# A change to a kernel

A Trainium2 kernel in raw Bass. Each change is traced through the code before it is run; then its result is given, and at the end why.

## The inputs

From the reference program:

~~~python
D_MODEL = 1024
BATCH = 1
SEQ = 512
DEPTH = 1
GRID_W = 64
CTX_LEN = 256
NORM_EPS = 1e-6
N_MOD = 6
NA_HEADS = 16
NA_HEAD_DIM = 64
NA_WIDTH = NA_HEADS * NA_HEAD_DIM
NA_KH = 8
NA_KW = 16
ROPE_BASE = 10000.0
SSD_WIDTH = 2 * D_MODEL
SSD_HEAD_DIM = 64
SSD_HEADS = SSD_WIDTH // SSD_HEAD_DIM
SSD_GROUPS = 4
SSD_STATE = 128
SSD_CONV = 5
SSD_CHUNK = 128
SSD_XBC = SSD_WIDTH + 2 * SSD_GROUPS * SSD_STATE
N_EXPERTS = 16
EXPERT_FF = 2048
EC_CAPACITY_FACTOR = 2
IN_COLS = 3 * NA_WIDTH + SSD_WIDTH + SSD_XBC + 2 * SSD_HEADS + 2 * D_MODEL
DEPTH_2 = 2
HEAD_DIM = 64
N_HEADS = D_MODEL // HEAD_DIM
N_HEADS_A = N_HEADS // 4
N_HEADS_B = N_HEADS // 4
N_HEADS_C = N_HEADS - N_HEADS_A - N_HEADS_B
WIDTH_A = N_HEADS_A * HEAD_DIM
WIDTH_B = N_HEADS_B * HEAD_DIM
WIDTH_C = N_HEADS_C * HEAD_DIM
DIFF_DIM = HEAD_DIM // 2
ROPE_THETA = 500000.0
ROPE_FRACTION = 4
Q_BLOCK = 128
MOBA_BLOCK = 256
MOBA_TOPK = 3
MOBA_Q_CHUNK = 32
SW_BLOCK = 128
CONV_WIDTH = 3
EPS = 1e-6
def setup_inputs(seed=0):
    out = dict(first_inputs(seed))
    for name, value in second_inputs(seed + 1).items():
        if name != "x":
            out[name + "_2"] = value
    return out
def setup_inputs(seed=0):
    import zlib
    import numpy as np
    out = dict(_drawn_inputs(seed))
    spreads = {}
    factors = {'norm_post_ffn': 7.358,
     'na_rpb': 8.0,
     'ssd_d_skip': 3.347,
     'g_mix_2': 3.477,
     'lambda_k1_2': 4.677,
     'lambda_q2_2': 3.232,
     'lambda_k2_2': 3.15,
     'g_diff_2': 5.768,
     'g_ffn_2': 3.087,
     'conv_b_2': 5.911,
     'g_final_2': 2.839}
    for name, (base, spread) in spreads.items():
        noise = np.random.default_rng([zlib.crc32(name.encode()), seed]).standard_normal(out[name].shape)
        drawn = base * np.exp(spread * noise) if base else spread * noise
        out[name] = jnp.asarray(drawn.astype(out[name].dtype))
    for name, factor in factors.items():
        out[name] = (out[name] * factor).astype(out[name].dtype)
    return out
~~~

## The kernel

This version passes the check below. Parts that the changes do not touch are left out, as marked.

~~~python
import itertools
import math
import numpy as np
import concourse.bass as bass
from concourse import mybir
from contextlib import ExitStack
F32 = mybir.dt.float32
I32 = mybir.dt.int32
ALU = mybir.AluOpType
ACT = mybir.ActivationFunctionType
AX = mybir.AxisListType
EPS = 1e-6
# ... lines 13 to 18 left out
    parts, at, n = [], {}, 0
# ... lines 20 to 22 left out
        at[name] = (n, n + a.shape[1])
# ... lines 24 to 26 left out
        at[group] = (sum(b - a for g, (a, b) in at.items() if len(g) == 1), n)
# ... lines 28 to 64 left out
        self.at, self.count, self.final = {}, {}, False
    def restart(self):
        self.count, self.final = {}, True
    def up(self, sem, *keys, by=1):
        v = self.count.get(id(sem), 0) + by
        self.count[id(sem)] = v
        for k in keys:
            assert self.at.setdefault(k, (sem, v)) == (sem, v), k
        return sem, by
    def now(self, sem, back=0):
        return sem, max(self.count.get(id(sem), 1) - back, 1)
# ... lines 76 to 92 left out
        self.n, self.taken, self.user, self.held = 0, {}, {}, set()
    def take(self, key, among=None):
        free = [k for k in among or range(len(self.bufs)) if k not in self.held]
        k = min(free, key=lambda k: self.taken.get(k, k - 100))
        self.n += 1
        before, self.taken[k], self.user[k], self.place[key] = self.user.get(k), self.n, key, k
        return self.bufs[k], before
    def hold(self, *keys):
        self.held.update(self.place[key] for key in keys)
    def let(self, *keys):
        for key in keys:
# ... lines 104 to 106 left out
    def of(self, key):
        return self.bufs[self.place.get(key, 0)]
# ... lines 109 to 139 left out
def build(nc, A, out):
    ctx = ExitStack()
    with ctx:
        arena = ctx.enter_context(nc.sbuf_tensor("arena", [128, 53200], F32))
        psum = ctx.enter_context(nc.psum_tensor("psum", [128, 4096], F32))
        sems = {}
        def S(name):
            if name not in sems:
                sems[name] = ctx.enter_context(nc.semaphore(name))
            return sems[name]
        M = Marks()
        up, at, now, mark = M.up, M.get, M.now, M.mark
# ... lines 152 to 157 left out
        def rep(ap, n):
            return ap.unsqueeze(1).to_broadcast([ap.shape[0], n, ap.shape[1]])
# ... lines 160 to 174 left out
        def con(name):
            return cplace[name]
        consts = place(at_["a"][1])
        csrc = con_load("a", consts)
        ident, ones, sel = con("ident"), con("ones"), con("sel")
        NW = 5
# ... lines 181 to 187 left out
        BASE = top[0]
# ... lines 189 to 193 left out
        PS = Pool([psum[:, 512 * i:512 * i + 512] for i in range(8)])
        PALL, PA, PG = list(range(8)), [3, 4, 5, 6, 7], [0, 1, 2]
# ... lines 196 to 201 left out
        slots = list(range(NW))
        def sp_block(sp, key, nk, n, src):
            buf, before = W.take(key, slots)
            if before:
                sp.wait_ge(*at("wfree", before))
            sp.dma_start(r3(buf[:, 0:nk * n], n), src).then_inc(*up(S(f"w_in{W.place[key]}"), ("wfull", key), by=16))
        def sp_cols(sp, nm, src, rows, c0, n, r0=0):
# ... lines 209 to 216 left out
        def open_bank(pe, key, pool):
            bank, before = PS.take(key, pool)
            if before:
                pe.wait_ge(*at("free", before))
            return bank
        def shaped(bank, l, r):
            return bank[0:math.prod(l.shape[1:]), 0:math.prod(r.shape[1:])]
        def pe_gemm(pe, nm, nkt, n, outs, stat, mov, pool, done):
            step = WSLOT // n
            for idx, i in enumerate(outs):
                b = open_bank(pe, (nm, i), pool)
                for kt in range(nkt):
                    if idx == 0 and kt % step == 0:
                        pe.wait_ge(*at("wfull", (nm, kt // step)))
                    w = wt(nm, kt, n)
                    l, r = stat(i, kt, w), mov(i, kt, w)
                    mm = pe.matmul(shaped(b, l, r), l, r, start=kt == 0, stop=kt == nkt - 1)
# ... lines 234 to 236 left out
                    if keys:
                        mm.then_inc(*up(S(done), *keys))
                yield
        def pe_turn(pe, key, pool, tiles, done):
            b = open_bank(pe, key, pool)
            for c, x in enumerate(tiles):
                k, m = x.shape[0], x.shape[1]
                t = pe.transpose(b[0:m, c * k:(c + 1) * k], x, ident[0:k, 0:k])
            t.then_inc(*up(S(done), ("full", key)))
# ... lines 246 to 287 left out
        rm, rx = small[:, 224:228], small[:, 228:232]
        ym, yx = small[:, 232:236], small[:, 236:240]
# ... lines 290 to 297 left out
        def dve_branch_root(dve, nm, i):
            dve_root(dve, ("ms", nm, 1, i), col(msum[0], i), col(msum[1], i), col(ym, i), ("ym", nm, i), col(rm, i), ("rm", nm, i))
        HALF = [slice(0, 512), slice(512, 1024)]
# ... lines 301 to 306 left out
        def act_tile_sums(act, nm, X, i, junk, halves=(0, 1)):
            for h in halves:
                act.wait_ge(*at("X", nm, i, h))
# ... lines 310 to 316 left out
        def dve_tile_rows(dve, nm, X, i, xn):
            dve_tile_root(dve, nm, i)
            dve.tensor_scalar(xn[:, i, 0:512], X[:, i, 0:512], rx[:, i:i + 1], None, ALU.mult).then_inc(*up(S("dve_xn"), ("xn", nm, i, 0)))
        def act_tile_rows(act, nm, X, i, xn):
            act.wait_ge(*at("rx", nm, i))
            act.activation(xn[:, i, 512:1024], X[:, i, 512:1024], ACT.Copy, bias=0.0, scale=rx[:, i:i + 1]).then_inc(*up(S("act_xn"), ("xn", nm, i, 1)))
        def pe_tile_turn(pe, nm, i, xn, pools):
            for h in range(2):
# ... lines 325 to 329 left out
                t.then_inc(*up(S("pe_turn"), ("full", key)))
# ... lines 331 to 353 left out
        HT = r3(sb(BASE, 6144), 768)
# ... lines 355 to 380 left out
        def pe_ada_product(pe, chunk, half):
            a = ("ada", chunk, half)
            b = open_bank(pe, a, PALL)
            for kt in range(8):
                if kt % 4 == 0:
                    pe.wait_ge(*at("wfull", (a, kt // 4)))
                g = kt % 3
                mm = pe.matmul(b[32 * g:32 * g + 32, :], cv3[:, kt, :], wt(a, kt, 512), start=kt < 3, stop=kt > 4)
                if kt % 4 == 3:
                    mm.then_inc(*up(S("pe_ada"), ("wfree", (a, kt // 4)), ("full", a) if kt == 7 else ("half", a)))
# ... lines 391 to 394 left out
        def pe_ada_cols(pe, chunk, half, r):
            b = open_bank(pe, ("cols", chunk, half), PALL)
            pe.wait_ge(*at("ada_r", ("ada", chunk, half)))
            for i in range(4):
                mm = pe.matmul(b[:, 2 * i:2 * i + 2], r[0:96, i * 128:(i + 1) * 128], sel[0:96, :], start=True, stop=True)
            mm.then_inc(*up(S("pe_ada"), ("full", ("cols", chunk, half))))
# ... lines 401 to 650 left out
        def pe_conv(pe, nm, i, pool):
            for part, a, z in ((1, 0, 512), (2, 512, 768)):
                b = open_bank(pe, (nm, i, part), pool)
                for kt in range(8):
                    if i == 0 and part == 1 and kt % 4 == 0:
                        pe.wait_ge(*at("wfull", (nm, kt // 4)))
                    if nm == "BF" and i == 0:
                        pe.wait_ge(*at("HT", *(("x", kt) if part == 1 else ("c", kt // 2))))
                    mm = pe.matmul(b[:, 0:z - a], wt(nm, kt, 512)[:, i * 128:(i + 1) * 128], HT[:, kt, a:z], start=kt == 0, stop=kt == 7)
# ... lines 660 to 662 left out
                mm.then_inc(*up(S("pe_conv"), *keys))
# ... lines 664 to 739 left out
        def pe_dt(pe):
            b = open_bank(pe, "dt", PALL)
            pe.wait_ge(*at("wfull", ("dt", 0)))
            w = r3(W.of(("dt", 0))[:, 0:512], 64)
            for i in range(6):
                for kt in range(8):
                    mm = pe.matmul(b[:, i * 64:(i + 1) * 64], HT[:, kt, i * 128:(i + 1) * 128], w[:, kt, :], start=kt == 0, stop=kt == 7)
            mm.then_inc(*up(S("pe_dt"), ("full", "dt"), ("wfree", ("dt", 0))))
# ... lines 748 to 753 left out
            pe.matmul(b[:, 192:384], con("uge"), a3[:, :, 32:64], start=True, stop=True).then_inc(*up(S("pe_dt"), ("full", "ac")))
            b = open_bank(pe, "atot", PALL)
            pe.matmul(b[:, 0:384], ones, d1, start=True, stop=True).then_inc(*up(S("pe_dt"), ("full", "atot")))
# ... lines 757 to 779 left out
        def dve_dt(dve):
# ... lines 781 to 784 left out
            dve.tensor_tensor(r3(dt, 64), r3(PS.of("dt")[:, 0:384], 64), rep(dtb, 6), ALU.add).then_inc(*up(v, ("free", "dt")))
# ... lines 786 to 803 left out
            dve.tensor_tensor(r3(d1, 64), r3(dt, 64), rep(nA, 6), ALU.mult).then_inc(*up(v, ("a",)))
# ... lines 805 to 808 left out
            dve.tensor_copy(ac3[:, :, 32:64], r3(b[:, 192:384], 32)).then_inc(*up(v, ("free", "ac"), ("ac",)))
# ... lines 810 to 814 left out
            dve.tensor_tensor(early, con("uge"), ident, ALU.subtract).then_inc(*up(v))
# ... lines 816 to 966 left out
        def pe_second(pe, g, n, pool):
# ... lines 968 to 975 left out
            for h in range(4):
                hh = 4 * hq + h
                mm = pe.matmul(y[:, hh * 64:hh * 64 + 64], r3(rows_of(n_of(g, n), 0), 128)[:, h, :], xs2[g % 2][:, c, hh * 64:hh * 64 + 64], start=True, stop=True)
            mm.then_inc(*up(S("pe_y"), ("yd", g, c, hq)))
# ... lines 980 to 1122 left out
        def dve_first(dve, g, n):
# ... lines 1124 to 1140 left out
            dve.copy_predicated(r3(rows_of(k, 0), 128), rep(early.bitcast(I32), 4), r3(rows_of(k, 1), 128)).then_inc(*up(S("dve_sel"), ("sel", g, n)))
# ... lines 1142 to 1180 left out
        def pool_first(pool, g, n):
# ... lines 1182 to 1184 left out
            pool.tensor_tensor(e, e, rep(CBB[c % 2], 4), ALU.mult).then_inc(*up(S("pool_M"), ("M", g, n)))
# ... lines 1186 to 1228 left out
        def pe_att_2(pe, J, pool):
            def scores(i, u):
                for c, (a, z) in enumerate(u.rows):
                    b = open_bank(pe, ("s2", J.id, i, c), pool)
# ... lines 1233 to 1237 left out
            def turn(i, u):
                for c, h in u.turns:
                    key = ("t2", J.id, i, c)
                    b = open_bank(pe, key, pool)
# ... lines 1242 to 1245 left out
            def values(i, u):
# ... lines 1247 to 1249 left out
                b = open_bank(pe, ("o2", J.id, p), pool)
# ... lines 1251 to 1259 left out
                for n, (dst, lhs, rhs) in enumerate(steps):
                    for h in range(2):
                        mm = pe.matmul(dst(b[64 * h:64 * h + 64, :]), lhs(h), rhs(h), start=n == 0, stop=n == len(steps) - 1)
                mm.then_inc(*up(S("pe_value"), ("full", ("o2", J.id, p))))
            def means(i, u):
                if u.last and u.two:
                    b = open_bank(pe, ("hm", J.id, u.pair), PG)
# ... lines 1267 to 1273 left out
        def act_att_2(act, J):
# ... lines 1275 to 1288 left out
            def outs(i, u):
# ... lines 1290 to 1295 left out
                elif u.last and p % 2:
# ... lines 1297 to 1383 left out
        def pe_rope_proj(pe, nm, i, src, key, pool):
            b = open_bank(pe, (key, "raw"), pool)
            if i == 0:
                pe.wait_ge(*at("wfull", (nm, 0)))
            for kt in range(8):
                mm = pe.matmul(b, wt(nm, kt, 256)[:, i * 128:(i + 1) * 128], src[:, kt, 0:512], start=kt == 0, stop=kt == 7)
            return mm
# ... lines 1391 to 1398 left out
        def dve_rope(dve, key, tmp, sin, half, dests, before=()):
# ... lines 1400 to 1437 left out
        mix = r3(sb(o + 4096, 2048), 1024)
# ... lines 1439 to 1444 left out
        nacos, nasin, near, edge = con("nacos"), con("nasin"), con("near"), con("edge")
# ... lines 1446 to 1452 left out
        class Near:
# ... lines 1454 to 1476 left out
            def values(self, u):
                V = nv2[u.n // 2]
                left = lambda j: lambda h: V[:, j, 64 * (4 * (u.n % 2) + 2 * u.r + h):64 * (4 * (u.n % 2) + 2 * u.r + h) + 64]
                pt = lambda a, n: lambda h: sb(PT1[h] + a, n)
                steps = [(lambda b: b, left(4 + e), pt(1024 + 512 * e, 512)) for e in range(2)]
                for g in (3, 2, 1):
                    q0 = 3 - g
                    steps.append((lambda b, q0=q0: b[:, 128 * q0:128 * q0 + 256], left(g),
                                  lambda h, q0=q0: r3(sb(PT1[h] + 128 * q0, 1280), 640)[:, :, 0:128]))
                steps.append((lambda b: b[:, 384:512], left(0), pt(384, 128)))
                steps.append((lambda b: b[:, 0:128], left(0), pt(512, 128)))
# ... lines 1488 to 1495 left out
            def pool_tables(self, pool, i):
                if i % 4 == 3 and i < 31:
                    pool_near_edge(pool, i // 4 + 1)
                elif i % 4 == 0 and i:
# ... lines 1500 to 1523 left out
        def pool_near_mid(pool, p):
            for c in range(2):
                if p:
                    pool.wait_ge(*at("max2", "na", 4 * p - 1, c))
                for e in range(2):
                    keys = [("near_tab", p, c, 1)] if e else []
                    pool.tensor_tensor(r3(ntab[c][1][:, 128 * e:128 * e + 128], 16), r3(braw[c], 32)[:, :, 16 * e:16 * e + 16],
                                       rep(near[:, 16 * e:16 * e + 16], 8), ALU.add).then_inc(*up(S("pool_near"), *keys))
# ... lines 1532 to 1538 left out
        def pe_na_qk(pe, n, pool):
            for r in range(4):
                nm, i = ("qk"[r // 2], n), r % 2
                mm = pe_rope_proj(pe, nm, i, HT, ("na", n, r), pool)
                mm.then_inc(*up(S("pe_qk"), ("full", (("na", n, r), "raw")), *([("wfree", (nm, 0))] if r == 1 else [])))
                if r > 1:
                    b = open_bank(pe, ("kc", n, i), pool)
                    for kt in range(8):
                        mm = pe.matmul(b[:, 0:256], wt(nm, kt, 256)[:, i * 128:(i + 1) * 128], HT[:, kt, 512:768], start=kt == 0, stop=kt == 7)
                    mm.then_inc(*up(S("pe_qk"), ("full", ("kc", n, i)), *([("wfree", (nm, 0))] if r == 3 else [])))
# ... lines 1549 to 1572 left out
        def wait_all(e, keys):
            for k in keys:
                e.wait_ge(*at(*k))
# ... lines 1576 to 1605 left out
        def dve_na_qk(dve, n, after=None):
# ... lines 1607 to 1609 left out
            for r in range(4):
                if r:
                    dve_na_rope(dve, n, r - 1)
                elif after is not None:
# ... lines 1614 to 1694 left out
        def pe_branch_na(pe):
            for half in range(2):
                if half:
                    run(pe_gates(pe, "n", 1, PALL))
# ... lines 1699 to 1701 left out
                run(pe_gemm(pe, ("bn", half), 8, 512, range(4), lambda i, kt, w: w[:, i * 128:(i + 1) * 128],
                            lambda i, kt, w: oT1[:, kt, :], PALL, "pe_branch"))
# ... lines 1704 to 1719 left out
        X = r3(sb(BASE, 4096), 1024)
        HTm = r3(sb(SB + 11264, 4096), 512)
        HT2 = r3(sb(PB, 4096), 512)
        def sp_out1(sp):
            for half in range(2):
                sp_cols(sp, ("wo1", half), A["w_out"], 1024, 512 * half, 512)
# ... lines 1726 to 1729 left out
        gam1 = sb(BASE + 4096, 1024)
        def pe_out1(pe):
            for j in range(8):
                pe.wait_ge(*at("uT", j))
            def banks_of(i):
                return [[PS.place[(("wo1", h), i)]] for h in range(2)]
            halves = [pe_gemm(pe, ("wo1", h), 8, 512, range(4), lambda i, kt, w: uT[:, kt, i * 128:(i + 1) * 128], lambda i, kt, w: w, PALL, "pe_out1")
                      for h in range(2)]
            for i in range(4):
# ... lines 1739 to 1742 left out
                if i:
                    pe_tile_turn(pe, "r1", i - 1, h2, banks_of(i - 1))
# ... lines 1745 to 1747 left out
            pe_tile_turn(pe, "r1", 3, h2, banks_of(3))
            pe_logits(pe, 3, banks_of(3))
        def act_out1(act):
            act.wait_ge(*at("branch_end"))
            act.dma_start(X, xT).then_inc(*up(S("X_io"), ("X_in",), by=16))
            for k in range(4):
                act.wait_ge(*at("gam", 2 if k < 2 else 5, k % 2))
            act.dma_start(gam1, gamD[0:1, :].rearrange("a n -> (a n)").partition_broadcast(128)).then_inc(*up(S("gain_in"), ("gam1",), by=16))
# ... lines 1756 to 1761 left out
            for i in range(4):
                for h in range(2):
                    act.wait_ge(*at("full", (("wo1", h), i)))
                    act_branch_half(act, "r1", h, i, PS.of((("wo1", h), i)), junk2)
                if i:
                    act_tile_cols(act, "r1", i - 1, 1, HTm, SC2, SH2)
                act_tile_sums(act, "r1", X, i, junk2)
                act_tile_rows(act, "r1", X, i, h2)
                act.dma_start(xD[:, i, :], X[:, i, :]).then_inc(*up(S("X_io"), *([("X_out",)] if i == 3 else []), by=16))
            act_tile_cols(act, "r1", 3, 1, HTm, SC2, SH2)
        def dve_out1(dve):
# ... lines 1773 to 1785 stand in the diff
                    dve_logits(dve, i - 2)
                dve_tile_rows(dve, "r1", X, i, h2)
            dve_logits(dve, 2)
            dve_tile_cols(dve, "r1", 3, 0, HTm, SC2, SH2)
            dve_logits(dve, 3)
        def pool_out1(pool):
            pool.memset(wr_, 0.0).then_inc(*up(S("pool_wr"), ("wr_0",)))
            pool.memset(small[:, 252:253], 0.0).then_inc(*up(S("pool_wr"), ("wr0",)))
# ... lines 1794 to 1798 left out
        MS = PB + 4 * WSLOT
        TS = DSLOT + 4 * WSLOT
        posf, kk_ = sb(MS, 512), sb(MS + 512, 512)
        posi = posf.bitcast(I32)
        aff = sb(MS + 1152, 64)
        slot, iota, m8, inv2 = sb(TS, 64), sb(TS + 64, 64), sb(TS + 128, 8), sb(TS + 136, 4)
# ... lines 1805 to 1809 left out
        def act_tables(act):
            act.wait_ge(*at("slot"))
            act.wait_ge(*at("xs", "r1", 3, 1))
# ... lines 1813 to 1828 left out
        def dve_angles(dve, n):
# ... lines 1830 to 1841 left out
            dve.tensor_scalar(kk_, ang, 1.0 / (2 * math.pi), 0.25 if turn else 0.0, ALU.mult, ALU.add).then_inc(*up(v))
            for step in (ALU.add, ALU.subtract):
                dve.wait_ge(*now(v))
                dve.tensor_scalar(kk_, kk_, MAGIC, None, step).then_inc(*up(v))
            for C in (C1, C2, C3):
                dve.wait_ge(*now(v))
                dve.scalar_tensor_tensor(out=ang, in0=kk_, scalar=-C, in1=ang, op0=ALU.mult, op1=ALU.add).then_inc(*up(v))
# ... lines 1849 to 1853 left out
        def dve_lambdas(dve):
# ... lines 1855 to 1860 left out
            dve.tensor_reduce(lamv[:, 0:4], r3(lam4[:, 0:128], 32), AX.X, ALU.add).then_inc(*up(v, ("lamsum",)))
# ... lines 1862 to 1865 left out
            for l in range(2):
                dve.tensor_scalar(lamv[:, 8 + l:9 + l], lamv[:, 8 + l:9 + l], -inits[l], None, ALU.add).then_inc(*up(v))
                dve.tensor_scalar(gd[:, l:l + 1], gd[:, l:l + 1], 1.0 - inits[l], None, ALU.mult).then_inc(*up(v))
            mark(("tables",), v)
        Pb, Pg = r3(sb(SB + 4096, 512), 128), r3(sb(SB + 4608, 512), 128)
        xgb, yob = r3(sb(SB, 1024), 128), sb(SB + 2048, 1024)
        PTm = [sb(SB + 1024 + 512 * i, 512) for i in range(2)]
        hidT = r3(sb(SB + 9216, 2048), 128)
# ... lines 1874 to 1880 stand in the diff
        def pe_logits(pe, i, pools):
            b = open_bank(pe, ("lgr", i), pools[0])
            if i == 0:
                pe.wait_ge(*at("wr"))
                pe.wait_ge(*at("sel16", 96))
            for h in range(2):
                pe.wait_ge(*at("HT", "r1", i, h))
            for kt in range(8):
                g = kt % 4
                mm = pe.matmul(b[32 * g:32 * g + 32, 0:128], r3(wr_, 32)[:, kt, :], HTm[:, kt, i * 128:(i + 1) * 128], start=kt < 4, stop=kt > 3)
            mm.then_inc(*up(S("pe_router"), ("full", ("lgr", i))))
            if i == 0:
                open_bank(pe, "logits", pools[1])
# ... lines 1894 to 1897 left out
        def pe_logit_rows(pe, i):
            pe.wait_ge(*at("logR", i))
            pe.matmul(PS.of("logits")[:, i * 16:(i + 1) * 16], logR[:, i * 128:(i + 1) * 128], sel16, start=True, stop=True).then_inc(
                *up(S("pe_router"), ("full", "logits") if i == 3 else ("logit", i)))
        def dve_logits(dve, i):
            key = ("lgr", i)
            dve.wait_ge(*at("full", key))
            dve.tensor_copy(logR[:, i * 128:(i + 1) * 128], PS.of(key)[:, 0:128]).then_inc(*up(S("dve_router"), ("free", key), ("logR", i)))
        def pe_router(pe):
            for i in range(4):
                if i == 0:
                    pe.wait_ge(*at("aff"))
# ... lines 1910 to 1917 stand in the diff
            for i in range(4):
                for hf_ in range(2):
                    act.wait_ge(*at("full", ("h2", i, hf_)))
                    act.activation(h2[:, i, hf_ * 512:hf_ * 512 + 512], PS.of(("h2", i, hf_)), ACT.Copy, bias=0.0, scale=1.0).then_inc(
                        *up(S("act_h2"), ("free", ("h2", i, hf_)), ("h2", i, hf_)))
        def dve_router(dve):
            v = S("dve_router")
            b = r3(PS.of("logits")[:, 0:64], 16)
            dve.wait_ge(*at("full", "logits"))
            dve.tensor_reduce(sv16[:, 0:4], b, AX.X, ALU.max).then_inc(*up(v))
            dve.wait_ge(*now(v))
            dve.tensor_tensor(r3(aff, 16), b, bc(sv16[:, 0:4], 16), ALU.subtract).then_inc(*up(v, ("free", "logits"), ("logmax",)))
            dve.wait_ge(*at("affe"))
            dve.tensor_reduce(sv16[:, 4:8], r3(aff, 16), AX.X, ALU.add).then_inc(*up(v))
            dve.wait_ge(*now(v))
            dve.reciprocal(sv16[:, 4:8], sv16[:, 4:8]).then_inc(*up(v))
# ... lines 1934 to 1955 stand in the diff
                dve.wait_ge(*at("full", ("xg", m - 1, 1)))
                dve.wait_ge(*at("Pg", m - 1, 3))
            for i in range(4):
                dve.tensor_tensor(r3(Pb[:, i, :], 64), bc(slot[:, i * 16 + 2 * m:i * 16 + 2 * m + 2], 64), rep(iota, 2),
                                  ALU.is_equal).then_inc(*up(S("dve_P"), ("Pm", m, i)))
        def pool_places(pool, m):
            if m:
                pool.wait_ge(*at("full", ("PT", m - 1)))
# ... lines 1964 to 1968 left out
        def pe_gather(pe, m, parts=(0, 1)):
            for q_ in parts:
                b = open_bank(pe, ("xg", m, q_), PALL)
                a, z = GATHER[q_]
                for kt in range(a, z):
                    for i in range(4):
# ... lines 1975 to 1978 left out
                        mm = pe.matmul(b[:, (kt - a) * 128:(kt - a + 1) * 128], h2[:, i, kt * 128:(kt + 1) * 128], Pb[:, i, :], start=i == 0, stop=i == 3)
                mm.then_inc(*up(S("pe_xg"), ("full", ("xg", m, q_))))
# ... lines 1981 to 1984 left out
            pe_turn(pe, ("PT", m), PALL, [Pg[:, i, :] for i in range(4)], "pe_turn")
# ... lines 1986 to 1999 left out
        def pe_scatter(pe, m):
# ... lines 2001 to 2003 left out
            for i in range(4):
                for n in range(2):
                    b = open_bank(pe, ("sc", m, i, n), PALL)
                    pe.matmul(b, PTm[m % 2][:, i * 128:(i + 1) * 128], yob[:, n * 512:n * 512 + 512], start=True, stop=True).then_inc(
                        *up(S("pe_sc"), ("full", ("sc", m, i, n))))
        def pe_last_sums(pe, tiles, pool):
            for i in tiles:
                for n in range(2):
                    b = open_bank(pe, ("sc", 7, i, n), pool)
# ... lines 2013 to 2027 left out
                        t = dve.tensor_copy(d, PS.of(key))
                    t.then_inc(*up(S("dve_sc"), ("free", key), ("moe", m, i, n)))
        def sp_once(sp, n):
            if n == 0:
                slots[:] = range(NW, NW + 8)
            elif n == 8:
                slots[:] = range(NW)
            elif n == 13:
                for h in range(2):
# ... lines 2037 to 2059 stand in the diff
            blocks = itertools.count()
            def block(key, src, r0, c0):
                if m == 0:
                    sp_once(sp, next(blocks))
                sp_block(sp, key, 2, 1024, src[r0:r0 + 256, c0:c0 + 1024].rearrange("(k p) n -> p k n", p=128))
            for s in range(2):
                for wn, w in (("g", A["w_exp_gate"]), ("u", A["w_exp_up"])):
                    for kb in range(4):
                        for j in range(2):
# ... lines 2069 to 2072 left out
        def pe_pair(pe, names, nkb, lhs, key):
            banks = [open_bank(pe, (key, n), PALL) for n in range(2)]
            for kb in range(nkb):
                for j in range(2):
                    pe.wait_ge(*at("wfull", (names[j], kb)))
                for k in range(2):
                    kt = 2 * kb + k
                    for n in range(2):
                        for j in range(2):
                            w = W.of((names[j], kb))[:, k * 1024 + n * 512:k * 1024 + n * 512 + 512]
                            mm = pe.matmul(banks[n][64 * j:64 * j + 64, :], lhs[:, kt, 64 * j:64 * j + 64], w, start=kt == 0, stop=kt == 2 * nkb - 1)
                            keys = [("wfree", (names[j], kb))] if k and n else []
                            if kt == 2 * nkb - 1 and j:
                                keys.append(("full", (key, n)))
                            if keys:
                                mm.then_inc(*up(S("pe_pair"), *keys))
                yield kb
        def pe_hidden_turn(pe, m, s):
            for n in range(2):
                pe.wait_ge(*at("hid", m, s, n))
                pe_turn(pe, ("hidT", m, s, n), PALL, [hidb[s][:, n * 512 + j * 128:n * 512 + (j + 1) * 128] for j in range(4)], "pe_turn")
        def pe_experts(pe, m):
            pe.wait_ge(*at("xgs", m, 0 if m else "a"))
            for s in range(2):
                for wn in ("g", "u"):
                    for kb in pe_pair(pe, [("e", m, s, wn, j) for j in range(2)], 4, xgb, ("hid", m, s, wn)):
# ... lines 2099 to 2101 left out
                        elif s == 0 and wn == "g" and kb == 1:
# ... lines 2103 to 2109 left out
            for kb in pe_pair(pe, [("d", m, j) for j in range(2)], 8, hidT, ("yo", m)):
# ... lines 2111 to 2117 left out
                elif kb == 5:
                    pe_last_sums(pe, range(3), [k for k in PALL if k not in [PS.place[(("yo", 7), n)] for n in range(2)]])
# ... lines 2120 to 2171 left out
        junkm = [hidb[0][:, HALF[h]] for h in range(2)]
        def pe_moe_end(pe):
# ... lines 2174 to 2177 left out
            pe_last_sums(pe, (3,), PALL)
            pe_last_scatter(pe, (3,))
        def act_moe_end(act):
            act.dma_start(gcon, gsrc).then_inc(*up(S("con_in"), ("gcon",), by=16))
            act.preload_act_table_set(LNEXP)
            for i in range(6):
# ... lines 2184 to 2187 left out
                if 0 < i < 5:
                    act_tile_sums(act, "r2", X, i - 1, junkm)
                    act_tile_rows(act, "r2", X, i - 1, h2)
                if i > 1:
                    act_tile_cols(act, "r2", i - 2, 1, HT2, attn_scale(0), None)
        def dve_moe_end(dve):
            dve.wait_ge(*at("gam2"))
            for i in range(6):
                if i < 4:
                    dve_branch_root(dve, "r2", i)
                    for h in range(2):
                        key = ("sc", 7, i, h)
                        dve.scalar_tensor_tensor(out=moe[:, i, HALF[h]], in0=PS.of(key), scalar=rm[:, i:i + 1], in1=gam2[:, HALF[h]], op0=ALU.mult,
                                                 op1=ALU.mult).then_inc(*up(S("dve_res"), ("free", key), ("mg", "r2", i, h)))
                        if i == 3:
                            if h == 0:
                                dve.wait_ge(*at("X_back", i))
                            dve.wait_ge(*now(S("dve_res")))
                            dve.tensor_tensor(X[:, i, HALF[h]], X[:, i, HALF[h]], moe[:, i, HALF[h]], ALU.add).then_inc(*up(S("dve_res"), ("X", "r2", i, h)))
                if 0 < i < 5:
                    dve_tile_rows(dve, "r2", X, i - 1, h2)
                if i > 1:
                    dve_tile_cols(dve, "r2", i - 2, 0, HT2, attn_scale(0), None)
        def pool_moe_end(pool):
            for i in range(3):
                pool.wait_ge(*at("X_back", i))
                for h in range(2):
                    pool.wait_ge(*at("mg", "r2", i, h))
                    pool.tensor_tensor(X[:, i, HALF[h]], X[:, i, HALF[h]], moe[:, i, HALF[h]], ALU.add).then_inc(*up(S("pool_res"), ("X", "r2", i, h)))
# ... lines 2217 to 2261 left out
        def pe_qk_2(pe, L, n, pool):
            for r in range(4):
                nm, i = (("q2", "k2")[r // 2], L, n), r % 2
                mm = pe_rope_proj(pe, nm, i, HT2, rope2(L, n, r), pool)
                mm.then_inc(*up(S("pe_qk"), ("full", (rope2(L, n, r), "raw")), *([("wfree", (nm, 0))] if i else [])))
# ... lines 2267 to 2320 left out
        def pe_first_2(pe, L, nm, v, tiles):
# ... lines 2322 to 2325 left out
            if tiles[-1] == 3:
                run(v)
                run(pe_qk_2(pe, L, 0, PALL))
        def pe_first_of_0(pe):
            v = pe_v_2(pe, 0, 0, PALL)
            for i in range(5):
                if i < 4:
                    pe_tile_turn(pe, "r2", i, h2, (PALL, PALL))
# ... lines 2334 to 2345 left out
        class Causal:
# ... lines 2347 to 2360 left out
            def table(self, u, c):
                return con("dilated" if u.n > 1 else "causal")[:, 384 - 128 * u.qt:512]
# ... lines 2363 to 2370 left out
            def values(self, u):
                V = sets2[u.n % 2][2]
# ... lines 2373 to 2394 left out
        def dve_out_2(dve, L):
            for half in range(2):
                for i in range(4):
                    key, d = (("wo", L, 0, half), i), X[:, i, HALF[half]]
# ... lines 2399 to 2401 left out
        def pe_last_out_2(pe, L):
            for j in (6, 7):
                pe.wait_ge(*at("oT2", L, j))
            for i in range(4):
                for half in range(2):
                    nm = ("wo", L, 6, half)
                    b = open_bank(pe, (nm, i), PALL)
                    if i == 0:
                        pe.wait_ge(*at("wfull", (nm, 0)))
                    for kt in range(2):
                        mm = pe.matmul(b, oT2[:, 6 + kt, i * 128:(i + 1) * 128], wt(nm, kt, 512), start=kt == 0, stop=kt == 1)
                    mm.then_inc(*up(S("pe_out2"), ("full", (nm, i)), *([("wfree", (nm, 0))] if i == 3 else [])))
                if i > 1:
                    pe_tile_turn(pe, ("f", L), i - 2, xnb, (PALL, PALL))
            mark(("attn_end", L), S("pe_out2"))
        def act_last_out_2(act, L):
            nm = ("f", L)
            for i in range(6):
                if i > 1:
                    act_tile_cols(act, nm, i - 2, 1, HT2, mlp_scale(L), None)
                if i < 4:
                    act_tile_sums(act, nm, X, i, junk3)
                if 0 < i < 5:
                    act_tile_rows(act, nm, X, i - 1, xnb)
        def dve_last_out_2(dve, L):
            nm = ("f", L)
            for i in range(6):
                if i < 4:
                    for half in range(2):
                        key, d = (("wo", L, 6, half), i), X[:, i, HALF[half]]
                        dve.wait_ge(*at("full", key))
                        dve.wait_ge(*at("Xo", L, half, i))
                        dve.tensor_tensor(d, PS.of(key), d, ALU.add).then_inc(*up(S("dve_X"), ("free", key), ("X", nm, i, half)))
                if i > 1:
                    dve_tile_cols(dve, nm, i - 2, 0, HT2, mlp_scale(L), None)
                if 0 < i < 5:
                    dve_tile_rows(dve, nm, X, i - 1, xnb)
# ... lines 2439 to 2443 left out
        def sp_mlp(sp, L):
            Wu = A["w_up_2"][L]
            for s in range(11):
                for kg in range(2):
                    key = (("up", L, s), kg)
                    buf, before = W.take(key, slots)
                    if before:
                        sp.wait_ge(*at("wfree", before))
                    for v in range(2):
                        sp.dma_start(r3(buf, 512)[:, :, 256 * v:256 * v + 256],
                                     Wu[kg * 512:kg * 512 + 512, 2816 * v + 256 * s:2816 * v + 256 * s + 256].rearrange("(k p) n -> p k n", p=128)).then_inc(
                            *up(S(f"w_in{W.place[key]}"), ("wfull", key) if v else ("whalf", key), by=16))
            for half in range(2):
                sp_cols(sp, ("dn", L, half), A["w_down_2"][L], 2816, 512 * half, 512)
        def pe_mlp(pe, L):
            pe_up_first(pe, L)
            for s in range(1, 11):
                run(pe_gemm(pe, ("up", L, s), 8, 512, range(4), lambda i, kt, w: w[:, i * 128:(i + 1) * 128], lambda i, kt, w: HT2[:, kt, :], PALL, "pe_up"))
            nm = ("dn", L, 0)
            banks = [open_bank(pe, (nm, i), PALL) for i in range(4)]
            for g in range(6):
                nk = 4 if g < 5 else 2
                pe.wait_ge(*at("wfull", (nm, g)))
                pe.wait_ge(*at("act", L, min(4 * g + 3, 21)))
                for i in range(4):
                    for kt in range(4 * g, 4 * g + nk):
                        mm = pe.matmul(banks[i], actT[:, kt, i * 128:(i + 1) * 128], wt(nm, kt, 512), start=kt == 0, stop=kt == 21)
                    keys = [("full", (nm, i))] if g == 5 else []
                    if i == 3:
                        keys.append(("wfree", (nm, g)))
                    if keys:
                        mm.then_inc(*up(S("pe_down"), *keys))
        def pe_up_first(pe, L):
            nm = ("up", L, 0)
            banks = [open_bank(pe, (nm, i), PALL) for i in range(4)]
            for t in range(2):
                for i in range(4):
                    if t == 0 and 0 < i < 3:
                        pe_tile_turn(pe, ("f", L), i + 1, xnb, (PALL, PALL))
                    for kt in range(8):
                        if i == 0 and kt % 4 == 0:
                            if t == 0:
                                pe.wait_ge(*at("wfull", (nm, kt // 4)))
                            for x in (2 * t, 2 * t + 1):
                                pe.wait_ge(*at("HT", ("f", L), x, kt // 4))
                        mm = pe.matmul(banks[i][:, 256 * t:256 * t + 256], wt(nm, kt, 512)[:, i * 128:(i + 1) * 128], HT2[:, kt, 256 * t:256 * t + 256],
                                       start=kt == 0, stop=kt == 7)
                        keys = [("wfree", (nm, kt // 4))] if t and i == 3 and kt % 4 == 3 else []
                        if t and kt == 7:
                            keys.append(("full", (nm, i)))
                        if keys:
                            mm.then_inc(*up(S("pe_up"), *keys))
        def pe_down_tile(pe, L, i):
            nm = ("dn", L, 1)
            b = open_bank(pe, (nm, i), PALL)
            for kt in range(22):
                if i == 0 and kt % 4 == 0:
                    pe.wait_ge(*at("wfull", (nm, kt // 4)))
                mm = pe.matmul(b, actT[:, kt, i * 128:(i + 1) * 128], wt(nm, kt, 512), start=kt == 0, stop=kt == 21)
                keys = [("full", (nm, i))] if kt == 21 else []
                if i == 3 and (kt % 4 == 3 or kt == 21):
                    keys.append(("wfree", (nm, kt // 4)))
                if keys:
                    mm.then_inc(*up(S("pe_down"), *keys))
# ... lines 2508 to 2511 left out
        def act_mlp(act, L):
            for n, (s, i) in enumerate(UPS):
# ... lines 2514 to 2517 left out
                elif n == 0:
# ... lines 2519 to 2550 left out
        def dve_down(dve, L, half, i, nm):
            key, d = (("dn", L, half), i), X[:, i, HALF[half]]
            dve.wait_ge(*at("full", key))
            dve.tensor_tensor(d, PS.of(key), d, ALU.add).then_inc(*up(S("dve_X"), ("free", key), ("X", nm, i, half)))
        def pe_between(pe):
            nm, v = ("a", 1), pe_v_2(pe, 1, 0, PALL)
            for i in range(4):
                pe_down_tile(pe, 0, i)
                if i:
                    pe_tile_turn(pe, nm, i - 1, xnb, (PALL, PALL))
            pe_first_2(pe, 1, nm, v, (0, 1))
            pe_tile_turn(pe, nm, 3, xnb, (PALL, PALL))
            pe_first_2(pe, 1, nm, v, (2, 3))
        def act_between(act):
            nm = ("a", 1)
            act.preload_act_table_set(LNEXP)
            for i in range(4):
                act_tile_sums(act, nm, X, i, junk3, (0,))
            for i in range(4):
                act_tile_sums(act, nm, X, i, junk3, (1,))
                act_tile_rows(act, nm, X, i, xnb)
# ... lines 2572 to 2577 left out
        def dve_between(dve):
# ... lines 2579 to 2581 left out
            for i in range(4):
                dve_down(dve, 0, 1, i, nm)
                dve_tile_rows(dve, nm, X, i, xnb)
# ... lines 2585 to 2592 left out
        def act_end(act):
            act.preload_act_table_set(LNEXP)
            for half in range(2):
                for i in range(4):
                    act_tile_sums(act, "end", X, i, junk3, (half,))
# ... lines 2598 to 2608 left out
        def sp_end(sp):
            for i in range(4):
                for h in range(2):
                    sp.wait_ge(*at("ob", i, h))
                    sp.dma_start(out[0, i * 128:(i + 1) * 128, HALF[h]], ob[:, i, HALF[h]]).then_inc(*up(S("out_done"), ("out", i, h), by=16))
# ... lines 2614 to 2779 left out
    consts, at = shape_constants()
# ... lines 2781 to 2791 left out
~~~

## The check

Each version is built for the chip and then run in the instruction-level simulator with its race detector on. The run must end, and the outputs must be finite and agree with the reference within bounds. A version can fail by a data race, a semaphore race, a deadlock, NaN or inf, wrong values, a read of memory that it has not written, or a refusal by the build. The simulator fills memory that was never written with NaN and refuses most reads of bytes that still belong to an earlier tile.

## Change 1, to the kernel above

~~~diff
--- before.py
+++ after.py
@@ -1773,13 +1773,15 @@
             dve.wait_ge(*at("gam1"))
             dve.wait_ge(*at("X_in"))
             for i in range(4):
-                dve_branch_root(dve, "r1", i)
                 for h in range(2):
                     key = (("wo1", h), i)
-                    dve.scalar_tensor_tensor(out=mix[:, i % 2, HALF[h]], in0=PS.of(key), scalar=rm[:, i:i + 1], in1=gam1[:, HALF[h]], op0=ALU.mult,
-                                             op1=ALU.mult).then_inc(*up(S("dve_res"), ("free", key), ("mg", "r1", i, h)))
-                    dve.wait_ge(*now(S("dve_res")))
-                    dve.tensor_tensor(X[:, i, HALF[h]], X[:, i, HALF[h]], mix[:, i % 2, HALF[h]], ALU.add).then_inc(*up(S("dve_res"), ("X", "r1", i, h)))
+                    dve.wait_ge(*at("full", key))
+                    dve.tensor_tensor(mix[:, i % 2, HALF[h]], PS.of(key), gam1[:, HALF[h]], ALU.mult).then_inc(*up(S("dve_res"), ("mg", "r1", i, h)))
+                dve_branch_root(dve, "r1", i)
+                dve.wait_ge(*now(S("dve_res")))
+                for h in range(2):
+                    dve.scalar_tensor_tensor(out=X[:, i, HALF[h]], in0=mix[:, i % 2, HALF[h]], scalar=rm[:, i:i + 1], in1=X[:, i, HALF[h]], op0=ALU.mult,
+                                             op1=ALU.add).then_inc(*up(S("dve_res"), ("free", (("wo1", h), i)), ("X", "r1", i, h)))
                 if i:
                     dve_tile_cols(dve, "r1", i - 1, 0, HTm, SC2, SH2)
                 if i > 1:
@@ -1874,7 +1876,7 @@
         hidb = [sb(DSLOT - 1024, 1024), sb(SB + 3072, 1024)]
         fsrc = con_load("f", iota)
         ytmp = mix.rearrange("p a b -> p (a b)")
-        wrk, slotT = ytmp[:, 0:512], ytmp[:, 512:1024]
+        wrk, taken = ytmp[:, 0:512], ytmp[:, 512:576]
         sv16 = small[:, 144:160]
         gam2 = h2.rearrange("p a b -> p (a b)")[:, 0:1024]
         logR = sb(MS, 512)
@@ -1910,8 +1912,14 @@
                     pe_turn(pe, "affT", PALL, [aff[:, k * 16:(k + 1) * 16] for k in range(4)], "pe_router")
                 for hf_ in range(2):
                     pe_turn(pe, ("h2", i, hf_), PALL, [HTm[:, hf_ * 4 + j, i * 128:(i + 1) * 128] for j in range(4)], "pe_turn")
-            pe.wait_ge(*at("slotT"))
-            pe_turn(pe, "slot", PALL, [slotT[0:16, i * 128:(i + 1) * 128] for i in range(4)], "pe_router")
+            pe.wait_ge(*at("taken"))
+            pe_turn(pe, "takenT", PALL, [wrk[0:16, i * 128:(i + 1) * 128] for i in range(4)], "pe_router")
+            b = open_bank(pe, "slot", PALL)
+            pe.wait_ge(*at("ones"))
+            pe.matmul(b[:, 0:64], con("ule"), taken, start=True, stop=False)
+            for i in range(3):
+                mm = pe.matmul(b[:, 16 * i + 16:64], ones, rep(taken[:, 16 * i:16 * i + 16], 3 - i), start=False, stop=i == 2)
+            mm.then_inc(*up(S("pe_router"), ("full", "slot")))
         def act_router(act):
             act.wait_ge(*at("logmax"))
             act.activation(aff, aff, ACT.Exp, bias=0.0, scale=1.0).then_inc(*up(S("act_router"), ("affe",)))
@@ -1934,22 +1942,19 @@
             dve.wait_ge(*now(v))
             dve.tensor_tensor(r3(aff, 16), r3(aff, 16), bc(sv16[:, 4:8], 16), ALU.mult).then_inc(*up(v, ("aff",)))
             dve.wait_ge(*at("full", "affT"))
-            dve.tensor_copy(wrk[0:16, :], PS.of("affT")[0:16, :]).then_inc(*up(v, ("free", "affT")))
             for n in range(8):
+                left = wrk[0:16, :] if n else PS.of("affT")[0:16, :]
+                if n:
+                    dve.wait_ge(*now(v))
+                dve.max(m8[0:16, :], left).then_inc(*up(v))
                 dve.wait_ge(*now(v))
-                dve.max(m8[0:16, :], wrk[0:16, :]).then_inc(*up(v))
-                dve.wait_ge(*now(v))
-                dve.match_replace(wrk[0:16, :], m8[0:16, :], wrk[0:16, :], -1.0).then_inc(*up(v))
-            dve.wait_ge(*now(v))
-            dve.tensor_scalar(wrk[0:16, :], wrk[0:16, :], 0.0, None, ALU.is_lt).then_inc(*up(v))
-            dve.wait_ge(*now(v))
-            dve.tensor_tensor_scan(slotT[0:16, :], wrk[0:16, :], wrk[0:16, :], 0.0, ALU.add, ALU.max).then_inc(*up(v))
-            dve.wait_ge(*now(v))
-            dve.tensor_tensor(slotT[0:16, :], slotT[0:16, :], wrk[0:16, :], ALU.mult).then_inc(*up(v, ("slotT",)))
+                dve.match_replace(wrk[0:16, :], m8[0:16, :], left, -1.0).then_inc(*up(v, *([("taken",)] if n == 7 else [] if n else [("free", "affT")])))
             dve.wait_ge(*at("iota"))
             dve.tensor_scalar(iota, iota, 1.0, None, ALU.add).then_inc(*up(v))
+            dve.wait_ge(*at("full", "takenT"))
+            dve.tensor_scalar(taken, PS.of("takenT")[:, 0:64], 0.0, None, ALU.is_lt).then_inc(*up(v, ("free", "takenT"), ("ones",)))
             dve.wait_ge(*at("full", "slot"))
-            dve.tensor_copy(slot, PS.of("slot")[:, 0:64]).then_inc(*up(v, ("free", "slot"), ("slot",)))
+            dve.tensor_tensor(slot, PS.of("slot")[:, 0:64], taken, ALU.mult).then_inc(*up(v, ("free", "slot"), ("slot",)))
             dve.wait_ge(*now(v))
         def dve_places(dve, m):
             if m:
@@ -2037,23 +2042,22 @@
                     sp.wait_ge(*at("full", (("wo1", h), 3)))
                 slots[:] = [NW + 8]
             elif n == 14:
-                wait_all(sp, [("mg", "r1", 3, 1), ("yx", "r1", 3)])
+                wait_all(sp, [("X", "r1", 3, 1), ("yx", "r1", 3)])
                 slots[:] = [NW + 9]
             elif n == 15:
+                slots[:] = [NW + 14]
+            elif n == 16:
                 sp.wait_ge(*at("X_out"))
                 wait_all(sp, [("xn", "r1", 3, 0), ("xn", "r1", 3, 1)])
                 slots[:] = [NW + 12, NW + 13]
-            elif n == 17:
+            elif n == 18:
                 sp.wait_ge(*at("full", ("h2", 3, 1)))
                 slots[:] = [NW + 10, NW + 11]
-            elif n == 19:
-                sp.wait_ge(*at("full", "slot"))
-                slots[:] = [NW + 14]
             elif n == 20:
                 slots[:] = range(NW + 8)
         def act_X_back(act):
-            for key in ((("e", 0, 0, "u", 1), 3), (("e", 0, 1, "g", 0), 0), (("d", 7, 0), 7)):
-                act.wait_ge(*at("wfull" if key[0][1] else "wfree", key))
+            for key in ((("e", 0, 1, "g", 0), 0), (("e", 0, 1, "g", 1), 0), (("d", 7, 0), 7)):
+                act.wait_ge(*at("wfull" if key[0][0] == "d" else "wfree", key))
             for i in range(4):
                 act.dma_start(X[:, i, :], xD[:, i, :]).then_inc(*up(S(f"x_in{i}"), ("X_back", i), by=16))
         def sp_experts(sp, m):
~~~

### Trace

1. The hunks in order.
 - Hunk 1 (`dve_out1`): both `wo1` banks are now multiplied by `gam1` into `mix[:, i % 2]` after only `full`. Then come the root and a fused `X = mix*rm + X`. The `free` mark moves from the PSUM reader to the X writer.
 - Hunk 2: `slotT` (`ytmp` 512:1024) becomes `taken` (`ytmp` 512:576).
 - Hunk 3 (`pe_router`): transposes `wrk` into bank `takenT`, then four matmuls into bank `slot`.
 - Hunk 4 (`dve_router`): the first max and replace read PSUM; the scan is gone; `taken` and `slot` are formed from PSUM.
 - Hunk 5 (SP): W slot NW+14 moves from n=19 to n=15 without its wait; the X and HTm slots shift by one; the n=14 wait changes key; `act_X_back` keys change.

2. Hunk 1, arithmetic. Old: (P*rm)*gam1 + X. New: (P*gam1)*rm + X. The value is equal up to rounding. The STT has two SBUF tensors starting at partition 0 and an SBUF pointer scalar, so it is legal, and no two start quadrants differ.

3. Hunk 1, same-engine hazards.
 - i=0 writes `mix[:,0]` in both halves, then `dve.wait_ge(*now(S("dve_res")))` covers both mg increments before either STT.
 - i=2 writes `mix[:,0]` again. The i=1 wait asked for a count later than both X increments of i=0, so the i=0 reads of mix are complete. i=3 is the same with slot 1.
 - `rm` is consumed after `dve_branch_root`; its body is left out. It was used there before with no further wait between, and now one more wait sits between, on a different semaphore. Nothing is weakened.

4. Hunk 1, bank release. `free` for h=0 rides on the first STT. Does the ACT read of the bank finish first? `dve_branch_root` takes `msum[0]` and `msum[1]`, the sums that `act_branch_half` makes from both banks, and marks `rm`. The STT needs rm, so it follows ACT's reads, and the PSUM multiply is covered by the `now` wait. `pe_tile_turn(..., banks_of(i - 1))` is therefore safe.

5. Hunk 1, two readers in one bank. Bank ("wo1",0),0:
 - ACT: `act.wait_ge(*at("full", ...))`, then `act_branch_half(..., PS.of((("wo1", h), i)), junk2)`.
 - DVE: `dve.wait_ge(*at("full", key))`, then `tensor_tensor(mix..., PS.of(key), ...)`.
 - Before, DVE reached the bank only after `dve_branch_root`, which depends on ACT's sums. Now both are released by the same PE increment, for i=0 to 3 and both halves. If DVE runs ahead on h=0, ACT starts there at the same moment.
 - The Trainium skill's PSUM page says that ScalarE-read with VectorE-read on one bank and quadrant raises PSUM_COLLISION and mostly returns wrong data. Nothing printed orders the two. This is a bank conflict on its face. Whether the check's detector reports read against read is not shown by the printed lines.

6. Hunk 4, first trip. n=0: `left` is `PS.of("affT")[0:16, :]`, 512 columns. `full affT` was awaited; max writes m8; `now(v)`; match_replace reads the same PSUM tensor and writes `wrk` with -1. There is one PSUM tensor per instruction, and `free affT` is on the last reader. n=1: the wait precedes max on `wrk`; n=7 carries `taken`. The removed copy's wait is replaced by `if n: wait`. Every m8 rewrite follows a wait on the previous replace. 64 entries are taken, as before.

7. Hunk 3, shapes. `wrk[0:16, i*128:...]` has k=16, m=128, so each transpose lands in `b[0:128, 16c:16c+16]`: token p of tile c, 64 columns, matching `[:, 0:64]`. `is_lt 0` picks the -1 marks. Softmax values are never negative.

8. Hunk 3, counting. With `ule` as lhsT, the first matmul gives the inclusive count inside a tile over 64 columns and clears the bits. i=0 adds tile 0's total to 16:64 (3 copies), i=1 to 32:64 (2), i=2 to 48:64 (1). Tile 3 receives totals 0, 1 and 2. Only the first has start=True, so no open sum is cleared. Multiplying by `taken` equals the old scan times mask. A 3-D moving operand into a 2-D output also stands in `pe.matmul(b[:, 192:384], con("uge"), a3[:, :, 32:64]...)`.

9. Is `con("ule")` defined and still resident? Its definition and group are left out. `ones` is taken from the resident `consts`; for `ule` the printed lines do not settle it.

10. Waits in the router. PE: `taken`, transpose, then `ones`. DVE: replace n=7, iota, `full takenT`, is_lt marking `ones`, `full slot`. Each side waits on something issued earlier by the other, so there is no cycle. The final product reads `taken` after PE's `full slot`, which itself needed `ones`, so it is complete.

11. Hunk 5, numbering. The block order s, wn, kb, j makes n=15 (u,1) kb 3, n=16 (s=1,g,0) kb 0, n=17 (s=1,g,1) kb 0. NW+12 and NW+13 are now filled at 16 and 17, and `act_X_back` waits for `wfree` of exactly those. `key[0][0] == "d"` selects `wfull` for the third key. HTm's slots take 18 and 19. This agrees.

12. Hunk 5, NW+14. Old: filled only after `sp.wait_ge(*at("full", "slot"))`, which ended the uses of `wrk` and `slotT`. New: n=15 has no wait; SP has last waited for ("X","r1",3,1) and ("yx","r1",3), both before the router begins.
 - The old wait points at the `ytmp` bytes, and the new n=14 key is when `mix` is last read. `mix` is 2048 words, exactly one block of 2×1024.
 - If the slot covers `ytmp` 0:576, the DMA races with `match_replace` on `wrk`, the transposes, and the matmuls over `taken`. It would be safe only if the slot starts at or beyond column 576. The slot's address is left out.

13. Does the n=14 change lose anything? X r1 3 1 follows mg r1 3 1, whose read of gam1 is the last one. It is stronger, not weaker.

14. Weighing. The arithmetic, the router handshake and the renumbering hold. Beside step 9's `ule`, two places stay open. One is the unordered ACT and DVE reads of the same `wo1` banks in step 5, present on every tile. The other is the block loaded early into NW+14 beside live `wrk` and `taken`, resting on an unseen address. Both would appear as an unordered access, and the bank overlap is met first. The narrow slot placement and a detector indifferent to paired reads would together let it through. The forecast is a race, with moderate confidence.

Verdict before the run: it fails with a data race (chance of passing: 47 in 100).

### Result

The version failed with a data race.

~~~text
PsumBankConflict: PSUM bank conflict (core 0): DVE READ(psum) and the earlier Activation READ(psum) both use PSUM bank 7, partitions 0-31, and nothing orders them: the earlier instruction is Activation instruction #778 and engine DVE is only synchronized with Activation instructions through #773.
Prior Instruction I-17529 : ACT Activation wait:S[pe_out1]>=1 out=[dt.float32@arena_set+17074:[[53200, 128], [1, 512]], dt.float32@arena_set+11906:[[53200, 128], [1, 1]]] in=[dt.float32@psum_set+3584:[[4096, 128], [1, 512]], 0, 0.03125, 0] func=ActivationFunctionType.Square  update:S[act_half]++1
Current Instruction I-12970 : DVE TensorTensor wait:S[pe_out1]>=1 out=[dt.float32@arena_set+36722:[[53200, 128], [1, 512]]] in=[dt.float32@psum_set+3584:[[4096, 128], [1, 512]], dt.float32@arena_set+16050:[[53200, 128], [1, 512]]] op=AluOpType.mult  update:S[dve_res]++1
~~~

## Trying a fix

Step 5 found this: in bank 7, Activation's Square I-17529 and DVE's TensorTensor I-12970 both wait only for pe_out1>=1; DVE is synchronized with Activation through #773, not #778. The product needs ACT's second sum, ("ms", "r1", 1, i), awaited first; the root can stay after it.

~~~diff
--- before.py
+++ after.py
@@ -1777,4 +1777,5 @@
                     key = (("wo1", h), i)
                     dve.wait_ge(*at("full", key))
+                    dve.wait_ge(*at("ms", "r1", 1, i))
                     dve.tensor_tensor(mix[:, i % 2, HALF[h]], PS.of(key), gam1[:, HALF[h]], ALU.mult).then_inc(*up(S("dve_res"), ("mg", "r1", i, h)))
                 dve_branch_root(dve, "r1", i)
~~~

ACT runs half 0 before half 1, so its second sum should put both bank reads before either DVE product, on all four tiles. ACT never waits for a product before its sums, so no cycle appears. The key is likely the one that dve_branch_root awaits. The unseen address of NW+14 beside wrk and taken, and the left-out definition of ule, could still show a second fault; passing is somewhat more likely than not. Chance of passing: 66 in 100.

The patched version failed with a data race.

~~~text
RaceCondition: Single-core race (core 0)
WRITE(arena) without proper synchronization with prior op WRITE(arena) that updates w_in19 to 16, but this WRITE only waited on w_in19 >= 0. The prior op is SDMA packets on HWDGE queue of SP (qSPDynamicHW) engines 0,1,2,3,4,5,6,7,8,9,10,11,12,13,14,15 (#111 on engine 0).
Prior Instruction I-252 :  SP DMACopy out=[dt.float32@arena_set+36722:[[53200, 128], [1024, 2], [1, 1024]]] in=[dt.float32@in_w_exp_up_dram_set+3670016:[[2048, 128], [262144, 2], [1, 1024]]] queue=qSPDynamicHW mode=Copy oob_is_err=True cce_op=AluOpType.bypass single_packet=False ant_dge_precooked=True  update:S[w_in19]+=16
[cut]
~~~

### A second try, on top of the first

The run shows the bank fault gone and another, hidden behind it, which step 12 left open. The prior DMA fills 36722 with 2 blocks of 1024 words from in_w_exp_up on w_in19, which is slot NW + 14. The first message put the DVE product's mix output at 36722 too. So the slot covers all 2048 words of mix, wrk (0:512) and taken (512:576) included. The current instruction is cut; it is likely match_replace into wrk. Change 1's n == 15 line drops the wait that kept this load behind the router. Restoring full "slot" would undo the early load and miss the last DVE read of taken. Instead both arrays must leave mix: wrk for the bytes of Pb, which DVE first fills after the router, and taken for slot, whose final product can run in place.

~~~diff
--- before.py
+++ after.py
@@ -1878,5 +1878,5 @@
         fsrc = con_load("f", iota)
         ytmp = mix.rearrange("p a b -> p (a b)")
-        wrk, taken = ytmp[:, 0:512], ytmp[:, 512:576]
+        wrk, taken = sb(SB + 4096, 512), slot
         sv16 = small[:, 144:160]
         gam2 = h2.rearrange("p a b -> p (a b)")[:, 0:1024]
~~~

Of mix, wrk and taken the early block then meets only mix, whose last read SP awaits through ("X", "r1", 3, 1). PE finishes reading wrk and taken before full "slot", which DVE awaits before it overwrites slot and, later, Pb; readers of slot wait for its final mark. The new risk is an unseen earlier occupant of Pb's bytes, though dve_places fills them at m = 0 with no wait of its own. A left-out use of ytmp, or ule, could still fail the run. Chance of passing: 76 in 100.

The patched version passed the check.

The run confirms that the two patches together cure both faults and keep the early load; it does not test the second alone, and the patched version was not run on a chip. Waiting for the second sum before the first product adds more order than half 0 needs and gives up that overlap. What the "ms" key marks, and that Pb's bytes are free, were guessed from left-out lines.

## Why change 1 failed

Two different engines on one PSUM bank and quadrant must be ordered, reads included; the check's first message and the Trainium skill's PSUM page say so. Before the change, `dve_branch_root(dve, "r1", i)` stood ahead of DVE's bank read and waited for the sums that ACT makes from both banks.

The second rule is that a DMA into bytes an engine still uses needs a wait on the last use; where the load is to come earlier, the later uses need other bytes, or must wait until the loaded block has been used. Before the change, `sp.wait_ge(*at("full", "slot"))` kept the block behind the router's uses of `ytmp`.

A chip would be harmed where the reads overlap. The page measures ScalarE-read with VectorE-read raising PSUM_COLLISION on 20 of 20 executes, with mostly wrong data read. DVE's earlier waits on `gam1` and `X_in` may stagger the first tile, but nothing holds the engines apart afterwards.

The trace in hindsight. Step 5 decided the first fault. It left open whether read against read is reported; the first message settles that it is.

Step 3 is false where it says that the body of `dve_branch_root` is left out: it is printed as one call of `dve_root` on ("ms", nm, 1, i), `msum[0]` and `msum[1]`. The verdict does not rest on it. What stays unseen is the body of `dve_root`.

Step 12 was right to leave NW+14 open, and it decided the second fault. The second message gives the slot's address: it starts at column 0 of `ytmp`, not at or beyond 576, so the way out that step 14 allowed was closed. The racing instruction is cut from that message, so that it is `match_replace` stays inferred; the pass after `wrk` and `taken` left `ytmp` fits it.

Step 9's doubt about `con("ule")` is likely closed, since the patched version leaves that matmul alone and passes.

To carry over. When a PSUM read is moved ahead of a wait on another engine's result, check whether that wait was all that kept the two engines' accesses to the bank apart; two engines' reads of one bank and quadrant, released by the same matmul increment, conflict unless something else orders them. When a load is moved ahead of its wait, check that every later user of its destination has moved out, or waits until the loaded block has been used.
